# A change to a kernel

A Trainium2 kernel in raw Bass. Each change is traced through the code before it is run; then its result is given, and at the end why.

## The inputs

From the reference program:

~~~python
D_MODEL = 2048
BATCH = 1
SEQ = 256
DEPTH = 2
HEAD_DIM = 128
N_HEADS_A = D_MODEL // HEAD_DIM
N_KV_A = 4
ROT_DIM = HEAD_DIM // 4
IDX_HEADS = 16
IDX_DIM = 64
IDX_ROT = IDX_DIM // 4
TOPK_MAX = 256
N_HEADS_B = D_MODEL // HEAD_DIM
N_KV_B = 4
BLOCK_Q = 128
PLE_DIM = 256
ROPE_THETA = 500000.0
LN_EPS = 1e-5
N_A_LAYERS = DEPTH // 2
N_B_LAYERS = DEPTH - N_A_LAYERS
ALPHA = (2.0 * DEPTH) ** 0.25
BETA = (8.0 * DEPTH) ** -0.25
WIDTH_A = N_HEADS_A * HEAD_DIM
KVW_A = N_KV_A * HEAD_DIM
SPLITS_A = tuple(int(c) for c in np.cumsum([WIDTH_A, KVW_A, KVW_A, WIDTH_A, IDX_HEADS * IDX_DIM, IDX_DIM]))
COLS_A = WIDTH_A + 2 * KVW_A + WIDTH_A + IDX_HEADS * IDX_DIM + IDX_DIM + IDX_HEADS
WIDTH_B = N_HEADS_B * HEAD_DIM
KVW_B = N_KV_B * HEAD_DIM
DEPTH_2 = 1
MIX_WIDTH = D_MODEL
MLA_WIDTH = D_MODEL // 2
HGRN_WIDTH = MIX_WIDTH - MLA_WIDTH
MLA_HEADS = 8
MLA_V_DIM = MLA_WIDTH // MLA_HEADS
MLA_NOPE_DIM = 128
MLA_ROPE_DIM = 64
MLA_Q_RANK = D_MODEL // 4
N_MOD = 6
def setup_inputs(seed=0):
    out = dict(first_inputs(seed))
    for name, value in second_inputs(seed + 1).items():
        if name != "x":
            out[name + "_2"] = value
    return out
def setup_inputs(seed=0):
    import zlib
    import numpy as np
    out = dict(_drawn_inputs(seed))
    spreads = {}
    factors = {'b_mod_2': 3.718,
     'post_mix_g_2': 4.153,
     'pre_mlp_g_2': 4.052,
     'post_mlp_g_2': 4.531,
     'q_norm_g_2': 8.0,
     'kv_norm_g_2': 8.0,
     'hgrn_norm_g_2': 18.612,
     'hgrn_lb_logits_fwd_2': 4.75,
     'hgrn_lb_logits_bwd_2': 4.359}
    for name, (base, spread) in spreads.items():
        noise = np.random.default_rng([zlib.crc32(name.encode()), seed]).standard_normal(out[name].shape)
        drawn = base * np.exp(spread * noise) if base else spread * noise
        out[name] = __import__('jax').numpy.asarray(drawn.astype(out[name].dtype))
    for name, factor in factors.items():
        out[name] = (out[name] * factor).astype(out[name].dtype)
    return out
~~~

## The kernel

This version passes the check below. Parts that the changes do not touch are left out, as marked.

~~~python
from collections import defaultdict, namedtuple
from contextlib import ExitStack
import concourse.bass as bass
from concourse import mybir
F32 = mybir.dt.float32
F32R = mybir.dt.float32r
I32 = mybir.dt.int32
U8 = mybir.dt.uint8
ACT = mybir.ActivationFunctionType
ALU = mybir.AluOpType
AXX = mybir.AxisListType.X
P = 128
RB = 2
# ... lines 14 to 83 left out
    at, slots, counts, before = 0, [], [], []
# ... lines 85 to 95 left out
    return slots, counts, before, sorted((last[k], k) for k in range(4))
# ... lines 97 to 106 left out
class Lane:
# ... lines 108 to 110 left out
    def at(self, key="step"):
        return self.base.get(key, 0) + self.n[key]
# ... lines 113 to 120 left out
    def loop(self, count, per, body, first=0):
        if count == 1:
            body(first)
            return
        if count <= 0:
            return
        start = {k: self.at(k) for k in set(per) | set(self.n)}
        with self.eng.Fori(0, count) as i:
            self.base = {k: start[k] + i * per[k] if per.get(k) else start[k] for k in start}
            self.n = defaultdict(int)
            body(i + first if first else i)
            got = {k: n for k, n in self.n.items() if n}
            assert got == {k: n for k, n in per.items() if n}, f"a turn counts {got}"
        self.base = {}
        self.n = defaultdict(int, {k: start[k] + count * per.get(k, 0) for k in start})
def heads_three_deep(lane, per, turn, count, unroll):
# ... lines 137 to 146 left out
    lane.loop(turns, per, body)
# ... lines 148 to 152 left out
def crossed(x, half, flip=False):
# ... lines 154 to 156 left out
    return bass.AP(tensor=x.tensor, offset=x.offset + d, ap=[x.ap[0], [2 * half, x.ap[2][1] // (2 * half)], [plane + half, 2], [1, half]])
# ... lines 158 to 177 left out
def memory(nc, ctx, d, out):
# ... lines 179 to 183 left out
    def sem(name):
        return ctx.enter_context(nc.semaphore(name))
    arena = nc.alloc_sbuf_tensor("arena", [P, WORDS], F32)
    base = nc.lookup_mloc(arena).addr
    def at(name, word, shape, dt=F32):
        n = 1
        for x in shape[1:]:
            n *= x
        assert word + (n // 4 if dt == U8 else n) <= WORDS, (name, word + n)
        return nc.alloc_sbuf_tensor_at(name, shape, dt, offset=base + 4 * word)
    raw_words = 4 * 4 * 512
    raw_arena = nc.alloc_sbuf_tensor("raw", [P, 4, 2048], F32)
    raw_base = nc.lookup_mloc(raw_arena).addr
    m.raw = raw_arena
    def at_raw(name, word, shape, dt=F32):
        n = 1
        for x in shape[1:]:
            n *= x
        assert word + n <= raw_words, (name, word + n)
        return nc.alloc_sbuf_tensor_at(name, shape, dt, offset=raw_base + 4 * word)
    m.hi, m.lo = sb("w_high", [P, RING, 2048], F32R), sb("w_low", [P, RING, 2048], F32R)
    m.xh, m.xl = sb("x_high", [P, KT, T], F32R), sb("x_low", [P, KT, T], F32R)
    m.const = sb("const", [P, NCONST])
    m.ident, m.ones = m.const[:, C_IDENT:C_IDENT + P], m.const[:, C_ONES:C_ONES + P]
    m.tri, m.late, m.ge = (m.const[:, c:c + P] for c in (C_TRI, C_LATE, C_GE))
    m.cond = sb("cond_row", [P, D])
    m.modc = sb("mod_columns", [P, MOD_TILES])
    m.modr = sb("mod_rows", [64, P])
    m.brow = sb("mod_bias_rows", [64, P])
    m.m_krd = sb("m_k_rope_rows", [P, RB, P])
    m.cs = sb("cos_sin", [P, 2, RB, NROT])
    m.st = sb("stats", [P, RB, 4, 6])
    m.mv = sb("mean_var", [P, 2 * RB, 2])
    m.rstd = sb("rstd", [P, 2 * RB])
    m.msq = sb("mean_square", [P, 2 * RB])
    m.x_sq = sb("x_square_sums", [P, RB, 4])
    m.dummy = sb("credit_word", [P, 1])
    m.res = at("residual", 0, [P, RB, D])
    m.posi = at("positions_i", 4096, [P, 2 * RB], I32)
    m.posf = at("positions_f", 4104, [P, 2 * RB])
    m.ang = at("angles", 4112, [P, RB, NROT])
    m.turns = at("angle_turns", 4112 + 2 * NROT, [P, RB, NROT])
    m.rot = at("rotary_rates", 4112 + 4 * NROT, [P, NROT])
    m.x0t = at("x_t", 0, [P, KT, T])
    m.pa = at("proj_a", 4096, [P, RB, 6224])
    m.a_ikt = at("a_index_keys_t", 0, [P, T])
    m.a_ikd = at("a_index_keys_twice", 256, [P, RB, 2, IDX_D])
    m.a_bias = at("a_bias", 1024, [P, 384])
    m.a_bias0 = at("a_causal_bias", 1408, [P, 384])
# ... lines 233 to 241 stand in the diff
    m.a_qt = at("a_q_t", 16544, [P, 2, 2 * T])
    m.a_nm = at("a_neg_max", 3840, [P, NKV, RB, GROUP])
    m.a_sum = at("a_sum", 3872, [P, NKV, RB, GROUP])
    m.a_rs = at("a_inverse_sum", 3904, [P, NKV, RB, GROUP])
    m.row_g = at("row_g", 4096, [P, D])
    m.row_b = at("row_b", 6144, [P, D])
    m.ple_w = at("ple_w", 8192, [P, 2, D])
    m.ple_pt = at("ple_p_t", 12800, [P, 2, T])
    m.ple_s = at("ple_gate", 13312, [P, 2, RB, 512])
    m.pb = at("proj_b", 4096, [P, RB, 5120])
    m.b_kt = at("b_keys_t", 14336, [P, NKV, T])
    m.b_z11 = at("b_scores_11", 15360, [P, NH * HD])
    m.b_qt = at("b_q_t", 17408, [P, 2, 2 * T])
    m.c_g1 = at("c_row_gain", 4096, [P, D])
    m.c_sc = at("c_row_scale", 6144, [P, D])
    m.c_sh = at("c_row_shift", 15360, [P, D])
    m.c_h = at("c_normed", 10240, [P, RB, D])
    m.pf = at("proj_f", 0, [P, RB, 2048])
    m.pq = at("proj_hq", 4096, [P, RB, 1024])
    m.pg = at("proj_hg", 6144, [P, RB, 1024])
    m.pv = at("proj_hi", 8192, [P, RB, 1024])
    m.h_lf = at("h_log_f", 10240, [P, RB, 2048])
    m.h_l0 = at("h_bound_logits", 14336, [P, 2, 2, 1024])
    m.h_e = at("h_decay", 14336, [P, 2, 2, 4, T])
    m.h_t = at("h_one_minus", 20736, [P, RB, 512])
    m.h_at = at("h_weights_t", 20736, [P, 2, 4, P])
    m.h_lfh = at("h_log_f_high", 21760, [P, 2, RB, P], F32R)
    m.h_lfl = at("h_log_f_low", 22272, [P, 2, RB, P], F32R)
    m.m_rg = at("m_norm_rows", 23136, [P, QRANK + KVRANK])
    m.h_kt = at("h_k_t", 23904, [P, 2, T])
    m.h_qt = at("h_q_t", 24416, [P, T])
    m.h_ms = at("h_mean_sq", 24672, [P, RB, HH])
    m.h_r = at("h_rstd", 24688, [P, RB, HH])
    m.pm = at_raw("proj_mla", 3 * 2048, [P, RB, 832])
    m.h_ks = at_raw("h_k_sum", 3 * 2048 + 1664, [P, T])
    m.m_rope = at_raw("m_rope", 3 * 2048 + 1920, [P, 2, ROPE])
    m.h_kd = nc.alloc_sbuf_tensor_at("h_keys", [P, 2, 4, T], F32, offset=nc.lookup_mloc(m.cond).addr)
    m.mq = at("mla_q", 0, [P, RB, MH, 256])
    m.mkv = at("mla_kv", 10240, [P, RB, 2048])
# ... lines 281 to 316 left out
    m.res_d = nc.dram_tensor("residual_kept", (T, D), F32).ap()
    m.s_landed = [sem(f"quarter_landed_{j}") for j in range(4)]
    m.s_raw_used = sem("raw_used")
    m.s_w_high = sem("w_high")
    m.s_w_used = sem("w_used")
    m.s_x_high_ready = sem("x_high_ready")
    m.s_x_low_ready = sem("x_low_ready")
    m.s_y_ready = sem("y_ready")
    m.s_const_landed = sem("const_landed")
    m.s_cond_landed = sem("cond_landed")
    m.s_xt_landed = [sem(f"x_t_landed_{c}") for c in range(4)]
    m.s_x_landed = sem("x_landed")
    m.s_pos_landed = sem("pos_landed")
    m.s_rows_landed = sem("rows_landed")
    m.s_rows2_landed = sem("rows2_landed")
    m.s_gain_rows_landed = sem("gain_rows_landed")
    m.s_x_scale = sem("x_scale")
    m.s_x_gains = sem("x_gains")
    m.s_ple_landed = sem("ple_landed")
    m.s_res_stored = sem("res_stored")
    m.s_out_stored = sem("out_stored")
    m.s_cond_ready = sem("cond_ready")
    m.s_mod_turned = sem("mod_turned")
    m.s_mod_row = sem("mod_row")
    m.s_brow_landed = sem("brow_landed")
    m.s_mod_stored = sem("mod_stored")
    m.s_pool_step = sem("pool_step")
    m.s_act_step = sem("act_step")
    m.s_dve_step = sem("dve_step")
    m.s_pe_step = sem("pe_step")
    m.s_angles_ready = sem("angles_ready")
    m.s_sin_ready = sem("sin_ready")
    m.s_var_ready = sem("var_ready")
    m.s_std_ready = sem("std_ready")
    m.s_ple_full = sem("ple_full")
    m.s_ple_free = sem("ple_free")
    m.s_x4_ready = sem("x4_ready")
    m.s_mlp_done = sem("mlp_done")
    m.s_res2_landed = sem("res2_landed")
    m.s_a_ready = sem("a_ready")
# ... lines 357 to 363 stand in the diff
    m.s_a_relu = sem("a_relu")
    m.s_a_idx_done = sem("a_idx_done")
    m.s_a_roped = sem("a_roped")
    m.s_a_qtp = sem("a_qtp")
    m.s_a_qtc = sem("a_qtc")
    m.s_a_z = sem("a_z")
    m.s_a_zc = sem("a_z_copied")
    m.s_a_nmax = sem("a_nmax")
    m.s_a_p = sem("a_p")
    m.s_a_ptp = sem("a_ptp")
    m.s_a_ptc = sem("a_ptc")
    m.s_a_o = sem("a_o")
    m.s_a_ogr = sem("a_ogr")
    m.s_a_ogt = sem("a_ogt")
    m.s_a_xh = sem("a_xh")
    m.s_a_done = sem("a_done")
    m.s_b_k_t = sem("b_k_t")
    m.s_b_k_copied = sem("b_k_copied")
    m.s_b_qtp = sem("b_qtp")
    m.s_b_qtc = sem("b_qtc")
    m.s_b_z = sem("b_z")
    m.s_b_zc = sem("b_z_copied")
    m.s_b_abs = sem("b_abs")
    m.s_b_l = sem("b_l")
    m.s_b_spr = sem("b_softplus_ready")
    m.s_b_sfx = sem("b_sfx")
    m.s_b_a1 = sem("b_a1")
    m.s_b_ex = sem("b_ex")
    m.s_b_o = sem("b_o")
    m.s_b_ogr = sem("b_ogr")
    m.s_b_ogt = sem("b_ogt")
    m.s_b_xh = sem("b_xh")
    m.s_b_done = sem("b_done")
    m.s_m_ready = sem("m_ready")
    m.s_m_krt_t = sem("m_krt_t")
    m.s_m_krt_c = sem("m_krt_c")
    m.s_m_qtp = sem("m_qtp")
    m.s_m_qtc = sem("m_qtc")
    m.s_m_s = sem("m_s")
    m.s_m_nmax = sem("m_nmax")
# ... lines 404 to 410 left out
    m.s_m_done = sem("m_done")
# ... lines 412 to 465 left out
def logits(m, c):
    w = GROUP * HD
    return m.pa[:, 0, w * c:w * c + w].rearrange("p (h t) -> p h t", h=GROUP), m.a_l1[:, GROUP * c:GROUP * c + GROUP, :]
def sync_program(nc, sp, m, d, out):
    lane = Lane(sp, m.s_pe_step)
    def load_quarter(st, u, j, src):
        at = quarter_at(st, u, j)
# ... lines 473 to 480 left out
    def load_unit(name, u, after=()):
# ... lines 482 to 549 left out
    def unit_by_unit(name):
        for u in range(1 if name == "c_f" else 0, PLAN[name].units):
            load_unit(name, u)
            if (name, u) == ("c_f", 1):
                sp.wait_ge(m.s_w_used, 4 * PLAN["c_f"].g0 + 8)
                for dr in range(2):
                    bring(m.h_md_in[dr][:], d.spans[:, 9 * P * dr:9 * P * (dr + 1)].rearrange("p (b c) -> p b c", b=9), m.s_h_md_landed)
                for dr, lb in enumerate((d.lb_f, d.lb_b)):
                    for slot in range(2):
                        bring(m.h_l0[:, dr, slot, :], rows(lb[slot], 1024), m.s_h_rows)
    for name in ("c_f", "c_hq", "c_hi", "c_mla", "c_hg", "uq", "ukv"):
        unit_by_unit(name)
    sp.wait_ge(m.s_m_pmt, 3)
    unit_by_unit("c_oh")
    sp.wait_ge(m.s_h_am, 2 * HH)
    bring(m.cond[:], rows(d.c, D), m.s_cond_landed)
    unit_by_unit("c_om")
    def x_rows():
        sp.wait_ge(m.s_m_done, MH + 2)
        sp.wait_ge(m.s_mod_stored, 48)
        bring(m.x_ga[:], rows(m.mod_d[2 * D:3 * D], D), m.s_gain_rows_landed)
        bring(m.x_pg[:], rows(d.post_mix_g, D), m.s_gain_rows_landed)
        bring(m.x_g1[:], rows(d.pre_mlp_g, D), m.s_gain_rows_landed)
        bring(m.x_sc[:], rows(m.mod_d[4 * D:5 * D], D), m.s_gain_rows_landed)
        sp.wait_ge(m.s_res_stored, 16)
        bring(m.res[:], m.res_d.rearrange(tokens, p=P), m.s_res2_landed)
        bring(m.x_sh[:], rows(m.mod_d[3 * D:4 * D], D), m.s_rows2_landed)
    x_rows()
    mlp = PLAN["mlp"]
    for u in range(mlp.units):
        load_unit("mlp", u)
    sp.wait_ge(m.s_raw_used, RAW_LAST[0][0] + 5)
    sp.wait_ge(m.s_mod_stored, 64)
    bring(m.z_gm[:], rows(m.mod_d[5 * D:6 * D], D), m.s_rows2_landed)
    sp.wait_ge(m.s_raw_used, RAW_LAST[1][0] + 5)
    bring(m.z_pg[:], rows(d.post_mlp_g, D), m.s_rows2_landed)
    for c in range(4):
        sp.wait_ge(m.s_mlp_done, RB * c + RB)
        bring(out.rearrange(tokens, p=P)[:, :, 512 * c:512 * c + 512], m.res[:, :, 512 * c:512 * c + 512], m.s_out_stored)
    sp.wait_ge(m.s_out_stored, 64)
# ... lines 590 to 596 stand in the diff
            pool.wait_ge(credits[n - 1][0], 1)
        nc.gpsimd.memset(m.dummy[:], 0.0).then_inc(s, k)
# ... lines 599 to 611 stand in the diff
    pool.wait_ge(m.s_h_consts, 64)
    for rb in range(RB):
        pool.wait_ge(m.s_r_free[rb], 6)
        gate = m.pg[:, rb, :].rearrange("p (h e) -> p h e", h=HH)
        nc.gpsimd.tensor_tensor(gate, gate, m.h_ng[:].unsqueeze(1).broadcast_to((P, HH, HD)), ALU.mult).then_inc(m.s_h_gain, 1)
    pool.wait_ge(m.s_h_tr, HH)
    nc.gpsimd.memset(m.mq[:].rearrange("p r h e -> p (r h) e")[:, :, NOPE + ROPE:], 0.0).then_inc(m.s_m_pad, 1)
    pool.wait_ge(m.s_gain_rows_landed, 64)
    nc.gpsimd.tensor_tensor(m.x_pg[:], m.x_pg[:], m.x_ga[:], ALU.mult).then_inc(m.s_x_gains, 1)
    pool.wait_ge(m.s_x_scale, 1)
    nc.gpsimd.tensor_tensor(m.x_g1[:], m.x_g1[:], m.x_sc[:], ALU.mult).then_inc(m.s_x_gains, 1)
def scalar_program(nc, act, m, d):
    lane = Lane(act, m.s_act_step)
    def high(st, u, js=range(4), aside=None):
        n = st.kq * st.width
        for j in js:
            at = quarter_at(st, u, j)
            act.wait_ge(m.s_landed[RAW_SLOT[at]], 16 * RAW_COUNT[at])
            act.wait_ge(m.s_w_used, 4 * (st.g0 + u) + j + 5 - RING)
            act.activation(m.hi[:, slot(st, u, j), 0:n], m.raw[:, RAW_SLOT[at], 0:n], ACT.Copy).then_inc(m.s_w_high, 1)
            if aside:
                aside(j)
    def high_unit(name, u, js=range(4), aside=None):
        high(PLAN[name], u, js, aside)
    def product(st, i, k):
        act.wait_ge(m.s_w_used, 4 * (st.g0 + 2 * i + k) + 8)
        return m.g[:, 2 * k:2 * k + 2, 0:st.width]
    def mod_store(part, first, last):
        act.wait_ge(m.s_mod_row, part)
        act.dma_start(m.mod_d[P * first:P * last].rearrange("(c p) -> c p", p=P), m.modr[0:last - first, :]).then_inc(m.s_mod_stored, 16)
    def mod_bias(first, last):
        act.dma_start(m.brow[0:last - first, :], d.b_mod.rearrange("(c p) -> c p", p=P)[first:last, :]).then_inc(m.s_brow_landed, 16)
    def gemm(name, take, next_too=True, late=0, aside=None):
        st = PLAN[name]
        def by(u):
            return aside and (lambda j: aside(4 * u + j + 4 - RING))
        def turn(i):
            high_unit(name, 2 * i + 1, aside=by(2 * i))
            take(st, i, 0)
            high_unit(name, 2 * i + 2, aside=by(2 * i + 1))
# ... lines 652 to 657 left out
            if aside and late:
                for j in range(min(3, 4 - late), RING):
                    by(2 * i + 1)(j)
            take(st, i, 1)
            if next_too and not late:
                high_unit(st.next, 0, [3])
        gemm_turns(st, turn, tail)
    def keep(tile, col, func=ACT.Copy):
        def take(st, i, k):
            src = product(st, i, k)
            act.activation(tile[:, :, bass.ds(col + st.width * (2 * i + k), st.width)], src, func).then_inc(m.s_g_free[k], 1)
        return take
    def nothing(st, i, k):
        pass
    def high_columns(k0, uses):
        for q in range(uses):
            n = lane.n["T"]
            act.wait_ge(m.s_t_full[n % 2], n // 2 + 1)
            act.activation(m.xh[:, k0 + 2 * q:k0 + 2 * q + 2, :], m.t[:, n % 2, :].rearrange("p (k t) -> p k t", k=2), ACT.Copy)\
               .then_inc(m.s_x_high_ready, 1)
            lane.n["T"] += 1
    def std(n, columns=RB):
        act.wait_ge(m.s_var_ready, n)
        act.activation(m.rstd[:, 0:columns], m.msq[:, 0:columns], ACT.Sqrt).then_inc(m.s_std_ready, 1)
    for c in range(4):
        act.wait_ge(m.s_xt_landed[c], 16)
        act.activation(m.xh[:, 4 * c:4 * c + 4, :], m.x0t[:, 4 * c:4 * c + 4, :], ACT.Copy).then_inc(m.s_x_high_ready, 1)
        high_unit("a_idx", 0, [c])
    mod_bias(0, MODS_FIRST)
    act.wait_ge(m.s_cond_landed, 16)
    act.activation(m.cond[:], m.cond[:], ACT.Silu).then_inc(m.s_cond_ready, 1)
    act.wait_ge(m.s_angles_ready, 1)
    act.activation(m.cs[:, 0], m.turns[:], ACT.Sin).then_inc(m.s_sin_ready, 1)
    act.activation(m.cs[:, 1], m.ang[:], ACT.Sin).then_inc(m.s_sin_ready, 1)
    act.wait_ge(m.s_sin_ready, 2)
    gemm("a_idx", keep(m.pa, 5120))
    def index_aside(b):
        if b == KEYS_AT:
            act.wait_ge(m.s_a_ktp, 1)
# ... lines 697 to 702 stand in the diff
        t = b - DOTS_AT + 1
        if 0 <= t < IDX_PAIRS:
            act.wait_ge(m.s_a_iqt, t + 1)
            act.activation(m.a_iqt[:, t % 2], m.t[:, 0, 0:T], ACT.Copy).then_inc(m.s_a_iqc, 1)
    gemm("a_qkv", keep(m.pa, 0), aside=index_aside)
    def exps(c):
        act.wait_ge(m.s_a_nmax, c + 1)
        lg0, lg1 = logits(m, c)
        for hh in range(GROUP):
            for rb, x in enumerate((lg0[:, hh], lg1[:, hh])):
                act.activation(x, x, ACT.Exp, bias=m.a_nm[:, c, rb, hh:hh + 1], accum_out=m.a_sum[:, c, rb, hh:hh + 1]).then_inc(m.s_a_p, 1)
    def a_scores_aside(b):
        if b == A_KEYS_AT:
            act.wait_ge(m.s_a_ktp, 2)
            act.activation(m.a_kt[:].rearrange("p (a k) t -> p a (k t)", a=2), m.t[:], ACT.Copy).then_inc(m.s_a_k_copied, 1)
        t = b - A_DOTS_AT
        if 0 <= t < PAIRS:
            act.wait_ge(m.s_a_z, t + 1)
            for hh, bank in enumerate((m.t[:, 1], m.u[:, 1])):
                h = HD * (2 * t + hh)
                act.activation(m.pa[:, 0, h:h + HD], bank[:, 0:HD], ACT.Copy, scale=HD ** -0.5).then_inc(m.s_a_zc, 1)
                act.activation(m.a_l1[:, 2 * t + hh], bank[:, HD:3 * HD], ACT.Copy, scale=HD ** -0.5).then_inc(m.s_a_zc, 1)
        t = b - A_DOTS_AT + 1
        if 0 <= t < PAIRS:
            act.wait_ge(m.s_a_qtp, t + 1)
            act.activation(m.a_qt[:, t % 2], m.t[:, 0, :], ACT.Copy).then_inc(m.s_a_qtc, 1)
        if b >= A_DOTS_AT + 4 and (b - A_DOTS_AT) % 2 == 0:
            exps((b - A_DOTS_AT) // 2 - 2)
    gemm("a_gate", keep(m.pa, 3072, ACT.Silu), late=2, aside=a_scores_aside)
    high_unit("a_out", 0, [2])
    def head_high(bank, h):
        return act.activation(m.xh[:, bass.ds(h, 1), :].rearrange("p k t -> p (k t)"), m.t[:, bank, T:2 * T], ACT.Copy)
    def group_high(c, transposed, done):
        act.wait_ge(transposed, c + 1)
        act.activation(m.xh[:, GROUP * c:GROUP * c + GROUP, :].rearrange("p (a k) t -> p a (k t)", a=2), m.pairs[c % 2][:], ACT.Copy).then_inc(done, 1)
    def probs_copied(c):
        for n in range(3):
            i = 3 * c + n
            act.wait_ge(m.s_a_ptp, i + 1)
# ... lines 742 to 774 left out
    def scores_aside(b):
# ... lines 776 to 779 left out
        if 0 <= t < PAIRS:
            act.wait_ge(m.s_b_z, t + 1)
            for hh, bank in enumerate((m.t[:, 1], m.u[:, 1])):
                h = HD * (2 * t + hh)
# ... lines 784 to 977 left out
        for rb in range(RB):
# ... lines 979 to 1001 left out
        for rb in range(RB):
# ... lines 1003 to 1040 left out
def vector_program(nc, dve, m, d):
    lane = Lane(dve, m.s_dve_step)
    stt = dve.scalar_tensor_tensor
# ... lines 1044 to 1057 left out
    def mod_tile(tile, at):
        dve.wait_ge(m.s_landed[RAW_SLOT[at]], 16 * RAW_COUNT[at])
        w = m.raw[:, RAW_SLOT[at], :]
        stt(w, w, 1.0, m.cond[:], ALU.mult, ALU.mult, accum_out=m.modc[:, tile:tile + 1]).then_inc(m.s_raw_used, 1)
    def mod_rows(part, first, last):
# ... lines 1063 to 1066 left out
        dve.tensor_tensor(m.modr[0:n, :], m.u[0:n, 0, 0:P], m.brow[0:n, :], ALU.add).then_inc(m.s_mod_row, 1)
# ... lines 1068 to 1104 left out
    def rope(x, heads, half, rates, rb, tmp, out=None):
# ... lines 1106 to 1109 left out
        for c in range(2):
            lane.did(dve.tensor_tensor(by[c], halves, view[c], ALU.mult))
        lane.sync()
        lane.did(dve.tensor_tensor(out[:, :, 0:half], by[0][:, :, 0, :], by[1][:, :, 1, :], ALU.subtract))
        lane.link(dve.tensor_tensor(out[:, :, half:2 * half], by[1][:, :, 0, :], by[0][:, :, 1, :], ALU.add))
# ... lines 1115 to 1118 left out
        for rb in range(RB):
            lane.did(dve.bn_aggr(m.mv[:, rb, :], m.st[:, rb, 0:n_chunks, :]))
        lane.sync()
    def mean_square():
        mean, var = m.mv[:, 0:RB, 0], m.mv[:, 0:RB, 1]
        lane.link(dve.tensor_tensor(m.msq[:, 0:RB], mean, mean, ALU.mult))
        stt(m.msq[:, 0:RB], m.msq[:, 0:RB], RMS_EPS, var, ALU.add, ALU.add).then_inc(m.s_var_ready, 1)
# ... lines 1126 to 1131 left out
                low_unit(following, 0, [3 if c else 2])
            low_columns(4 * c, 2)
    for c in range(4):
        k = slice(4 * c, 4 * c + 4)
        dve.wait_ge(m.s_x_high_ready, c + 1)
        dve.tensor_tensor(m.xl[:, k, :], m.x0t[:, k, :], m.xh[:, k, :].bitcast(F32), ALU.subtract).then_inc(m.s_x_low_ready, 1)
        lane.n["xh"] += 1
        low_unit("a_idx", 0, [c])
    dve.wait_ge(m.s_pos_landed, 48)
    lane.link(dve.tensor_copy(m.posf[:], m.posi[:]))
    na = ROT_A + ROT_I
    for rb in range(RB):
        lane.did(dve.tensor_scalar(m.ang[:, rb, 0:na], m.rot[:, 0:na], m.posf[:, rb:rb + 1], None, ALU.mult))
        lane.did(dve.tensor_scalar(m.ang[:, rb, na:], m.rot[:, na:], m.posf[:, RB + rb:RB + rb + 1], None, ALU.mult))
    lane.sync()
    lane.link(dve.tensor_scalar(m.turns[:], m.ang[:], 0.15915494309189535, ROUND, ALU.mult, ALU.add))
    lane.link(dve.tensor_scalar(m.turns[:], m.turns[:], ROUND, None, ALU.subtract))
    for part in (TWO_PI_HI, TWO_PI_MID, TWO_PI_LO):
        lane.link(stt(m.ang[:], m.turns[:], -part, m.ang[:], ALU.mult, ALU.add))
    lane.link(dve.tensor_scalar(m.ang[:], m.ang[:], -3.1415925, 3.1415925, ALU.max, ALU.min))
    lane.link(stt(m.turns[:], m.ang[:], -1.0, m.ang[:], ALU.mult, ALU.max))
    dve.tensor_scalar(m.turns[:], m.turns[:], -1.0, 1.5707963267948966, ALU.mult, ALU.add).then_inc(m.s_angles_ready, 1)
    dve.wait_ge(m.s_cond_ready, 1)
    gemm("a_idx")
    products_kept("a_idx")
    dve.wait_ge(m.s_sin_ready, 2)
    for rb in range(RB):
        rope(m.pa[:, rb, 5120:5120 + (IDX_H + 1) * IDX_D].rearrange("p (h e) -> p h e", e=IDX_D)[:, :, 0:2 * ROT_I], IDX_H + 1, ROT_I, ROT_A, rb, m.a_rope)
    dve.wait_ge(m.s_const_landed, 16)
    dve.memset(m.a_bias0[:, P:T], 0.0)
    dve.tensor_copy(m.a_bias0[:, 0:P], m.tri)
    lane.link(dve.tensor_copy(m.a_bias0[:, T:384], m.tri))
    dve.tensor_copy(m.a_score[:], m.a_bias0[:]).then_inc(m.s_a_ready, 1)
    dve.wait_ge(m.s_a_ready, 1)
    blocks = (slice(0, P), slice(P, 384))
    def index_aside(b):
        t, k = b - DOTS_AT, (b - DOTS_AT) % 2
        if 0 <= t < IDX_PAIRS:
            dve.wait_ge(m.s_a_relu, 2 * t + 2)
# ... lines 1171 to 1183 stand in the diff
            lane.sync()
            for rb in range(RB):
                lane.did(dve.match_replace(m.a_score[:, blocks[rb]], m.a_top[:, rb, :], m.a_score[:, blocks[rb]], TAKEN))
            lane.sync()
        if b == BEST_AT + ROUNDS:
            lane.link(dve.tensor_scalar(m.a_bias[:], m.a_score[:], -2e38, NEG, ALU.is_gt, ALU.mult))
            lane.link(dve.tensor_tensor(m.a_bias[:], m.a_bias[:], m.a_bias0[:], ALU.add))
    gemm("a_qkv", aside=index_aside)
    products_kept("a_qkv")
    for rb in range(RB):
        rope(m.pa[:, rb, 0:(NH + NKV) * HD].rearrange("p (h e) -> p h e", e=HD)[:, :, 0:2 * ROT_A], NH + NKV, ROT_A, 0, rb, m.a_rope)
    dve.memset(m.a_nm[:], 0.0).then_inc(m.s_a_roped, 1)
    dve.wait_ge(m.s_a_roped, 1)
    def biased(c):
        dve.wait_ge(m.s_a_zc, 4 * (2 * c + 2))
        lg0, lg1 = logits(m, c)
        for lg, first, last in ((lg0, 0, P), (lg1, P, 384)):
            lane.did(dve.tensor_tensor(lg, lg, m.a_bias[:, first:last].unsqueeze(1).broadcast_to((P, GROUP, last - first)), ALU.add))
        lane.sync()
        lane.did(dve.tensor_reduce(m.a_nm[:, c, 0], lg0, AXX, ALU.max, negate=True))
        dve.tensor_reduce(m.a_nm[:, c, 1], lg1, AXX, ALU.max, negate=True).then_inc(m.s_a_nmax, 1)
    def a_scores_aside(b):
        if 2 <= b - A_DOTS_AT <= 2 * NKV and (b - A_DOTS_AT) % 2 == 0:
            biased((b - A_DOTS_AT) // 2 - 1)
    gemm("a_gate", late=2, aside=a_scores_aside)
    low_unit("a_out", 0, [2])
    def head_low(bank, h):
        xl, xh = (x[:, bass.ds(h, 1), :].rearrange("p k t -> p (k t)") for x in (m.xl, m.xh))
        return dve.tensor_tensor(xl, m.t[:, bank, T:2 * T], xh.bitcast(F32), ALU.subtract)
    def group_low(c, high_ready, done):
        dve.wait_ge(high_ready, c + 1)
        xl, xh = (x[:, GROUP * c:GROUP * c + GROUP, :].rearrange("p (a k) t -> p a (k t)", a=2) for x in (m.xl, m.xh))
        dve.tensor_tensor(xl, m.pairs[c % 2][:], xh.bitcast(F32), ALU.subtract).then_inc(done, 1)
    def a_gated(c):
        dve.wait_ge(m.s_a_p, 2 * GROUP * (c + 1))
        lane.link(dve.reciprocal(m.a_rs[:, c], m.a_sum[:, c]))
        dve.wait_ge(m.s_a_o, c + 1)
        for hh in range(GROUP):
            h, g = slice(HD * hh, HD * hh + HD), 3072 + HD * (GROUP * c + hh)
            for rb in range(RB):
                ins = stt(m.a_og[:, c % 2, rb, h], m.pairs[c % 2][:, rb, h], m.a_rs[:, c, rb, hh:hh + 1], m.pa[:, rb, g:g + HD], ALU.mult, ALU.mult)
                if (hh, rb) != (GROUP - 1, RB - 1):
# ... lines 1226 to 1237 left out
    def norm_and_embed(name_out, name_ple, layer):
        def add(st, i, k):
# ... lines 1240 to 1243 left out
            stt(m.res[:, :, chunk(u)], m.res[:, :, chunk(u)], ALPHA, m.g[:, 2 * k:2 * k + 2, :], ALU.mult, ALU.add).then_inc(m.s_g_free[k], 1)
# ... lines 1245 to 1247 left out
        gemm(name_out, add, late=2)
        lane.sync()
        spread(4)
        dve.tensor_scalar(m.msq[:, 0:RB], m.mv[:, 0:RB, 1], LN_EPS, None, ALU.add).then_inc(m.s_var_ready, 1)
        dve.wait_ge(m.s_rows_landed, 32 * (layer + 1))
        inverse_std(layer + 1)
        def layer_normed(c):
            x = [m.res[:, rb, chunk(c)] for rb in range(RB)]
            for rb in range(RB):
                lane.did(stt(x[rb], x[rb], m.mv[:, rb, 0:1], m.row_g[:, chunk(c)], ALU.subtract, ALU.mult))
            lane.sync()
            for rb in range(RB):
                stt(x[rb], x[rb], m.rstd[:, rb:rb + 1], m.row_b[:, chunk(c)], ALU.mult, ALU.add).then_inc(m.s_y_ready, 1)
# ... lines 1261 to 1263 left out
        def embed(st, i, k):
# ... lines 1265 to 1269 left out
            if (layer, u) == (1, 2):
                dve.wait_ge(m.s_rows2_landed, 48)
                lane.did(stt(m.c_g1[:], m.c_sc[:], 1.0, m.c_g1[:], ALU.add, ALU.mult))
            dve.wait_ge(m.s_g_free[k], s + 2)
            dve.wait_ge(m.s_ple_full, 4 * layer + u + 1)
            dve.tensor_tensor(m.ple_s[:, k], m.ple_s[:, k], m.u[:], ALU.mult).then_inc(m.s_ple_free, 1)
            dve.wait_ge(m.s_ple_free, 4 * layer + u + 2)
            ins = dve.tensor_tensor(x, x, m.ple_s[:, k], ALU.add)
# ... lines 1278 to 1293 left out
    def masked(c):
        dve.wait_ge(m.s_b_zc, 4 * (2 * c + 2))
        z01, z2 = scores(m, c)
        for z in (z01[:, 0], z2):
            z = z.rearrange("p (h t) -> p h t", h=GROUP)
            lane.did(dve.tensor_tensor(z, z, m.late.unsqueeze(1).broadcast_to((P, GROUP, P)), ALU.add))
        lane.sync()
    def magnitudes(c):
        for out, z in zip((m.b_sp[c], m.b_sp2[c]), scores(m, c)):
            stt(out[:], z, -1.0, z, ALU.mult, ALU.min).then_inc(m.s_b_abs, 1)
    def softplus(c):
        dve.wait_ge(m.s_b_l, 2 * c + 2)
        for out, z in zip((m.b_sp[c], m.b_sp2[c]), scores(m, c)):
            stt(out[:], z, 0.0, out[:], ALU.max, ALU.add).then_inc(m.s_b_spr, 1)
# ... lines 1308 to 1312 left out
    def gate_group(c):
        dve.wait_ge(m.s_b_o, c + 1)
        g = 3072 + GROUP * HD * c
        dve.tensor_tensor(m.b_og[:, c % 2], m.pairs[c % 2][:], m.pb[:, :, g:g + GROUP * HD], ALU.mult).then_inc(m.s_b_ogr, 1)
# ... lines 1317 to 1349 left out
    def normed(x, gain, shift, out, following):
        def scaled(c):
            for rb in range(RB):
                lane.did(stt(out[:, rb, chunk(c)], x[:, rb, chunk(c)], m.rstd[:, rb:rb + 1], gain[:, chunk(c)], ALU.mult, ALU.mult))
            lane.sync()
            o = out[:, :, chunk(c)]
            dve.tensor_tensor(o, o, shift[:, chunk(c)].unsqueeze(1).broadcast_to((P, RB, 512)), ALU.add).then_inc(m.s_y_ready, 1)
# ... lines 1357 to 1363 left out
    def forget_gates(u):
# ... lines 1365 to 1368 left out
        lane.link(dve.tensor_scalar(m.h_t[:], f, -1.0, 1.0, ALU.mult, ALU.add))
        lane.link(dve.tensor_tensor(m.h_t[:], m.h_t[:], bound, ALU.mult))
        dve.tensor_tensor(f, f, m.h_t[:], ALU.add).then_inc(m.s_h_fr, 1)
# ... lines 1372 to 1400 left out
    def decayed(h, group):
        dve.wait_ge(m.s_h_ex, 4 * h + 2 * group + 2)
        for l in range(4):
# ... lines 1404 to 1406 left out
            lane.did(dve.tensor_tensor(keys, crossed(m.h_kt[:], half), crossed(e, half), ALU.mult))
            ins = dve.tensor_tensor(crossed(e, half, True), queries, crossed(e, half, True), ALU.mult)
# ... lines 1409 to 1415 left out
    def heads_slot(n):
# ... lines 1417 to 1425 left out
        if h < HH and s == 0:
            dve.wait_ge(m.s_h_k1, h + 1)
            dve.tensor_tensor(m.h_ks[:], m.h_kt[:, 0], m.h_kt[:, 1], ALU.add).then_inc(m.s_h_kc, 1)
# ... lines 1429 to 1444 left out
    def mla_norm(n):
        if n == MLA_STD_SLOT - 1:
# ... lines 1447 to 1456 left out
            lane.link(dve.tensor_tensor(m.msq[:], m.mv[:, :, 0], m.mv[:, :, 0], ALU.mult))
            stt(m.msq[:], m.msq[:], RMS_EPS, m.mv[:, :, 1], ALU.add, ALU.add).then_inc(m.s_var_ready, 1)
        if n == MLA_STD_SLOT + 1:
            inverse_std(4, 2 * RB)
            for s, n0 in parts:
                for rb in range(RB):
                    ins = stt(m.pm[:, rb, s], m.pm[:, rb, s], m.rstd[:, n0 + rb:n0 + rb + 1], m.m_rg[:, s], ALU.mult, ALU.mult)
# ... lines 1464 to 1489 left out
    def h_mean_squares(heads, n):
        dve.wait_ge(m.s_h_sq, RB * n)
        dve.tensor_scalar(m.h_ms[:, :, heads], m.h_ms[:, :, heads], 1.0 / HD, RMS_EPS, ALU.mult, ALU.add).then_inc(m.s_h_ms1, 1)
# ... lines 1493 to 1495 left out
    def h_normed(first, last):
        for h in range(first, last):
            e = slice(HD * h, HD * h + HD)
            for rb in range(RB):
                ins = stt(m.pq[:, rb, e], m.pq[:, rb, e], m.h_r[:, rb, h:h + 1], m.pg[:, rb, e], ALU.mult, ALU.mult)
# ... lines 1501 to 1525 left out
    for rb in range(RB):
# ... lines 1527 to 1533 left out
    def mla_slot(n):
        h, odd = divmod(n - MLA_FIRST_SLOT, 2)
        if 0 <= h < MH and odd:
            dve.wait_ge(m.s_m_s, h + 1)
            lane.link(dve.tensor_reduce(m.m_nm[:, h % 2], m.t[:, 1, :].rearrange("p (r s) -> p r s", r=RB), AXX, ALU.max, negate=True))
            dve.tensor_scalar(m.m_nm[:, h % 2], m.m_nm[:, h % 2], mscale, None, ALU.mult).then_inc(m.s_m_nmax, 1)
        if 0 <= h - 1 < MH and odd:
# ... lines 1541 to 1544 left out
            for rb in range(RB):
                ins = dve.tensor_scalar(m.m_og[:, rb], m.u[:, 1, P * rb:P * rb + P], m.m_rs[:, c % 2, rb:rb + 1], None, ALU.mult)
# ... lines 1547 to 1549 left out
        if 0 <= h - 2 < MH and not odd:
            c = h - 2
            dve.wait_ge(m.s_m_xh, c + 1)
            dve.tensor_tensor(m.xl[:, c, :], m.u[:, 1, T:2 * T], m.xh[:, c, :].bitcast(F32), ALU.subtract).then_inc(m.s_m_done, 1)
# ... lines 1554 to 1561 left out
    def add_mix(b):
# ... lines 1563 to 1565 left out
        dve.tensor_tensor(x, x, m.g[:, 2 * k:2 * k + 2, :], ALU.add).then_inc(m.s_g_free[k], 1)
# ... lines 1567 to 1589 left out
    def mix_gain(c):
        x = m.mix[:, :, chunk(c)]
        lane.did(dve.tensor_tensor(x, x, m.x_pg[:, chunk(c)].unsqueeze(1).broadcast_to((P, RB, 512)), ALU.mult))
# ... lines 1593 to 1608 left out
    for c in range(4):
        for rb in range(RB):
            x = m.res[:, rb, chunk(c)]
            stt(x, m.mix[:, rb, chunk(c)], m.rstd[:, rb:rb + 1], x, ALU.mult, ALU.add).then_inc(m.s_x_added, 1)
    low_unit("mlp", 0, [1])
    dve.wait_ge(m.s_x_sq, 2 * 4)
    lane.link(dve.tensor_reduce(m.msq[:, 0:RB], m.x_sq[:], AXX, ALU.add))
    dve.tensor_scalar(m.msq[:, 0:RB], m.msq[:, 0:RB], 1.0 / D, RMS_EPS, ALU.mult, ALU.add).then_inc(m.s_var_ready, 1)
# ... lines 1617 to 1630 left out
    def hidden_quarter(q, last):
        for k in range(8):
# ... lines 1633 to 1644 left out
            if k >= 4:
                if last and k == 7:
                    dve.wait_ge(m.s_rows2_landed, 96)
                    lane.link(dve.tensor_tensor(m.z_pg[:], m.z_pg[:], m.z_gm[:], ALU.mult))
# ... lines 1649 to 1653 left out
                ins = dve.tensor_tensor(y, y, products, ALU.add) if q else dve.tensor_copy(y, products)
# ... lines 1655 to 1659 left out
    def gain_chunk(c):
        y = m.y[:, :, chunk(c)]
        lane.did(dve.tensor_tensor(y, y, m.z_pg[:, chunk(c)].unsqueeze(1).broadcast_to((P, RB, 512)), ALU.mult))
# ... lines 1663 to 1669 left out
    for c in range(4):
        for rb in range(RB):
            x = m.res[:, rb, chunk(c)]
            stt(x, m.y[:, rb, chunk(c)], m.rstd[:, rb:rb + 1], x, ALU.mult, ALU.add).then_inc(m.s_mlp_done, 1)
def tensor_program(nc, pe, m, d):
    lane = Lane(pe, m.s_pe_step)
# ... lines 1676 to 1694 left out
    def gemm(name, after=None, first=None, aside=None):
# ... lines 1696 to 1714 left out
    def blocks(b, src):
# ... lines 1716 to 1719 left out
    def columns(x, uses, y_total=0, per_chunk=0):
        base = lane.n["y"]
        for q in range(uses):
# ... lines 1723 to 1725 left out
            blocks(b, lambda kt, rb: x[:, rb, T * q + P * kt:T * q + P * kt + P])
        lane.n["y"] += y_total
    def arriving(x, y_total, per_chunk):
        def go(st):
            n, y = lane.n["T"], lane.n["y"]
            pe.wait_ge(m.s_g_free[0], st.s0 // 2 + 1)
            def arrive(c):
                if per_chunk:
                    pe.wait_ge(m.s_y_ready, y + per_chunk * (c + 1))
                for q in (2 * c, 2 * c + 1):
                    blocks(bank_for_columns(), lambda kt, rb: x[:, rb, T * q + P * kt:T * q + P * kt + P])
# ... lines 1737 to 1739 left out
                    pe.wait_ge(m.s_t_free[b], (n + 2 * c + 2 + 1 - b) // 2 + 1)
                quarter(st, 0, c, 0, 4 * c, c == 0, c == 3, middle=(lambda: arrive(c + 1)) if c < 3 else None)
            lane.n["y"] += y_total
        return go
    def columns_split():
        n = lane.n["T"]
        for b in range(2):
            pe.wait_ge(m.s_t_free[b], (n + 1 - b) // 2 + 1)
    def pieces(dst, src, n, sem):
        for a in range(n):
            ins = pe.transpose(dst(a), src(a), m.ident)
        ins.then_inc(sem, 1)
    def first_columns(st):
        pe.wait_ge(m.s_g_free[0], st.s0 // 2 + 1)
        for j in range(4):
            pe.wait_ge(m.s_x_low_ready, j + 1)
            quarter(st, 0, j, 0, 4 * j, j == 0, j == 3)
    gemm("a_idx", None, first_columns)
    pe.wait_ge(m.s_const_landed, 16)
    def keys(src, col0, banks):
        for kv in range(NKV):
            for rb in range(RB):
                c = T * (kv % 2) + P * rb
                ins = pe.transpose(banks[:, kv // 2, c:c + P], src[:, rb, col0 + HD * kv:col0 + HD * kv + HD], m.ident)
        return ins
    def index_aside(b):
        if b == KEYS_AT:
            pe.wait_ge(m.s_a_ready, 1)
            pe.wait_ge(m.s_a_k_t, 2)
            pieces(lambda rb: m.u[:, 1, P * rb:P * rb + P], lambda rb: m.a_ikd[:, rb].rearrange("p a e -> p (a e)"), RB, m.s_a_ktp)
        t = b - DOTS_AT
        if 0 <= t < IDX_PAIRS:
            pe.wait_ge(m.s_a_iqc, t + 1)
            if t:
                pe.wait_ge(m.s_a_relu, 2 * t)
            for hh, bank in enumerate((m.t[:, 1], m.u[:, 1])):
                e = slice(IDX_D * hh, IDX_D * hh + IDX_D)
                pe.matmul(bank[:, 0:P], m.a_iqt[e, t % 2, 0:P], m.a_ikt[e, 0:P], start=True, stop=True)
                ins = pe.matmul(bank[:, P:384], m.a_iqt[e, t % 2, P:T], m.a_ikt[e, :], start=True, stop=True)
# ... lines 1779 to 1788 stand in the diff
            pe.wait_ge(m.s_a_relu, 2 * IDX_PAIRS)
            pe.wait_ge(m.s_a_roped, 1)
            keys(m.pa, 2048, m.t).then_inc(m.s_a_ktp, 1)
        t = b - A_DOTS_AT
        if 0 <= t < PAIRS:
            pe.wait_ge(m.s_a_qtc, t + 1)
            if t:
                pe.wait_ge(m.s_a_zc, 4 * t)
            for hh, bank in enumerate((m.t[:, 1], m.u[:, 1])):
                kv, q = (2 * t + hh) // GROUP, m.a_qt[:, t % 2, T * hh:T * hh + T]
                pe.matmul(bank[:, 0:P], q[:, 0:P], m.a_kt[:, kv, 0:P], start=True, stop=True)
                ins = pe.matmul(bank[:, P:384], q[:, P:T], m.a_kt[:, kv, :], start=True, stop=True)
            ins.then_inc(m.s_a_z, 1)
        t = b - A_DOTS_AT + 1
        if 0 <= t < PAIRS:
            if t == 0:
                pe.wait_ge(m.s_a_k_copied, 2)
            query_pieces(m.pa, 0, t, m.s_a_qtp)
    def query_pieces(proj, q0, t, transposed):
        def src(a):
            q = q0 + HD * (2 * t + a // 2)
            return proj[:, a % 2, q:q + HD]
        pieces(lambda a: m.t[:, 0, P * a:P * a + P], src, 4, transposed)
    gemm("a_gate", aside=a_scores_aside)
    gate = PLAN["a_gate"]
    def probs_transposed(c):
        pe.wait_ge(m.s_a_p, 2 * GROUP * (c + 1))
        lg0, lg1 = logits(m, c)
        for n, (lg, first) in enumerate(((lg0, 0), (lg1, 0), (lg1, P))):
            i = 3 * c + n
            if i < 4:
                pe.wait_ge(m.s_g_free[i // 2], (gate.s0 + gate.units) // 2 + 1)
            else:
                pe.wait_ge(m.s_a_ptc, i - 3)
            pieces(lambda hh: m.g[:, i % 4, P * hh:P * hh + P], lambda hh: lg[:, hh, first:first + P], GROUP, m.s_a_ptp)
    def attend_group(c, probs, v, ready, split, done):
        pe.wait_ge(*ready)
        if c >= 2:
            pe.wait_ge(split, c - 1)
        banks = m.pairs[c % 2]
        for hh in range(GROUP):
            h = slice(HD * hh, HD * hh + HD)
# ... lines 1831 to 1834 left out
    def group_columns(c, og, gated, transposed):
        pe.wait_ge(gated, c + 1)
        pieces(lambda a: m.pairs[c % 2][:, a // 4, P * (a % 4):P * (a % 4) + P],
               lambda a: og[:, c % 2, a % 2, HD * (a // 2):HD * (a // 2) + HD], 2 * GROUP, transposed)
    def a_attend(c):
        v = [m.pa[:, s, 2560 + HD * c:2560 + HD * c + HD] for s in range(RB)]
# ... lines 1841 to 1862 left out
    def norm_and_embed(name_out, name_ple, layer, first):
        gemm(name_out, None, first)
        pe.wait_ge(m.s_ple_landed, 32 * (layer + 1))
        def embed(u):
            pe.wait_ge(m.s_ple_free, 4 * layer + u + 1)
            for rb in range(RB):
                for k in range(2):
                    ins = pe.matmul(m.u[:, rb, :], m.ple_pt[:, k, P * rb:P * rb + P], m.ple_w[:, k, bass.ds(512 * u, 512)],
# ... lines 1871 to 1882 left out
    pe.wait_ge(m.s_ple_free, 5)
    mod_turn(0, MODS_FIRST)
    kvq = PLAN["b_kvq"]
    def scores_aside(b):
# ... lines 1887 to 1892 left out
        if 0 <= t < PAIRS:
# ... lines 1894 to 1896 left out
            for hh, bank in enumerate((m.t[:, 1], m.u[:, 1])):
                kv, q = (2 * t + hh) // GROUP, m.b_qt[:, t % 2, T * hh:T * hh + T]
# ... lines 1899 to 1942 left out
    pe.wait_ge(m.s_ple_free, 9)
# ... lines 1944 to 1971 left out
    def heads_slot(n):
        h, s = divmod(n, 6)
        p = h - 1
        if h < HH and s == 0:
# ... lines 1976 to 1981 left out
            pieces(lambda a: m.u[:, 1, P * a:P * a + P], lambda a: m.pf[:, a % 2, 1024 * (a // 2) + HD * h:1024 * (a // 2) + HD * h + HD], 4, m.s_h_tr)
# ... lines 1983 to 2062 left out
    for rb in range(RB):
# ... lines 2064 to 2069 left out
    def head_columns(q):
        pe.wait_ge(m.s_y_ready, h_y + q + 1)
        blocks(bank_for_columns(), lambda kt, rb: m.pq[:, rb, T * q + P * kt:T * q + P * kt + P])
# ... lines 2073 to 2090 left out
    def mla_slot(n):
        if n == 0:
# ... lines 2093 to 2097 left out
            pieces(lambda rb: m.u[:, 1, P * rb:P * rb + P], lambda rb: m.m_krd[:, rb], RB, m.s_m_krt_t)
            for c, bank in enumerate((m.t[:, 0], m.t[:, 1], m.u[:, 0], m.u[:, 1])):
                if c == 3:
                    pe.wait_ge(m.s_m_krt_c, 1)
                pieces(lambda a: bank[:, P * a:P * a + P],
                       lambda a: m.mkv[:, a % 2, (NOPE + VD) * (2 * c + a // 2):(NOPE + VD) * (2 * c + a // 2) + NOPE], 4, m.s_m_ktp)
        h, odd = divmod(n - MLA_FIRST_SLOT, 2)
        if 0 <= h < MH and not odd:
            pe.wait_ge(m.s_m_ktc, 4)
            pieces(lambda a: m.t[:, 0, P * a:P * a + P], lambda a: m.mq[:, a % 2, h, P * (a // 2):P * (a // 2) + P], 4, m.s_m_qtp)
        if 0 <= h - 1 < MH and not odd:
            pe.wait_ge(m.s_m_p, 2 * h)
            pieces(lambda a: m.u[:, 0, P * a:P * a + P], lambda a: m.m_lg[:, a // 2, P * (a % 2):P * (a % 2) + P], 4, m.s_m_ptp)
        if 0 <= h - 2 < MH and not odd:
            pe.wait_ge(m.s_m_ogr, h - 1)
            pieces(lambda rb: m.u[:, 1, T + P * rb:T + P * rb + P], lambda rb: m.m_og[:, rb], RB, m.s_m_ogt)
# ... lines 2114 to 2120 left out
        if 0 <= h - 1 < MH and odd:
            c = h - 1
            pe.wait_ge(m.s_m_ptc, c + 1)
            if c:
                pe.wait_ge(m.s_m_done, c + 2)
# ... lines 2126 to 2139 left out
        for rb in range(RB):
# ... lines 2141 to 2145 left out
    for b in range(8):
# ... lines 2147 to 2149 left out
        if j == 0:
            pe.wait_ge(m.s_m_done, 4 + 4 * u + 2)
        pe.wait_ge(m.s_raw_used, quarter_at(om, u, j) + 5)
        for rb in range(RB):
# ... lines 2154 to 2161 left out
    def hidden_columns(q, k):
        pe.wait_ge(m.s_g_free[k % 2], mlp.s0 // 2 + 4 * q + k // 2 + 2)
        for half in range(2):
            b = (t0 + half) % 2
            pe.wait_ge(m.s_t_free[b], (t0 + half) // 2 + 4 * q + k + 1)
            blocks(b, lambda kt, rb: m.ur[:, k % 2, rb, T * half + P * kt:T * half + P * kt + P])
# ... lines 2168 to 2213 left out
def packed(inputs):
# ... lines 2215 to 2218 left out
    def pieces(w, width):
        k = w.reshape(w.shape[0] // P, P, 4, width).transpose(2, 1, 0, 3)
        return k.reshape(1, 4, P, -1)
# ... lines 2222 to 2225 left out
    out = {
# ... lines 2227 to 2233 left out
        "uq": pieces(inputs["w_uq_2"][0], 384), "ukv": pieces(inputs["w_ukv_2"][0], 512),
# ... lines 2235 to 2290 left out
~~~

## The check

Each version is built for the chip and then run in the instruction-level simulator with its race detector on. The run must end, and the outputs must be finite and agree with the reference within bounds. A version can fail by a data race, a semaphore race, a deadlock, NaN or inf, wrong values, a read of memory that it has not written, or a refusal by the build. The simulator fills memory that was never written with NaN and refuses most reads of bytes that still belong to an earlier tile. The race detector takes semaphore waits and drains, with what follows from them, as order. Queue order serves between TensorE's matmuls and transposes, except in the row-tile case below; on another engine it does not order a compute instruction's write after an earlier compute instruction's read, whatever the distance. It also counts as data races, when nothing orders them, two engines on one PSUM bank and 32-partition quadrant, reads included; two matmuls from different row tiles of one tiling mode into one bank and quadrant; and two Pool instructions in which different Q7 cores both read or both write the same 16 partitions, the cores being counted from each operand's start partition. A wait on an engine's compute instruction covers its earlier compute instructions. Most reads of SBUF or PSUM bytes last written under another tensor's name are refused, padding included.

## Change 1, to the kernel above

~~~diff
--- before.py
+++ after.py
@@ -233,9 +233,7 @@
     m.a_score = at("a_index_score", 1792, [P, 384])
     m.a_top = at("a_top8", 2176, [P, 2, 8])
     m.a_rope = at("a_rope", 2192, [P, 2, 20 * 2 * ROT_A])
-    m.a_iqs = at("a_index_q", 2192, [P, 2, RB, P])
     m.a_iqt = at("a_index_q_t", 2704, [P, 2, T])
-    m.a_iws = at("a_index_w", 16544, [P, 2, RB, 2])
     m.a_rl = at("a_index_relu", 16552, [P, 2, 2, 384])
     m.a_kt = at("a_keys_t", 0, [P, NKV, T])
     m.a_l1 = at("a_logits_1", 18432, [P, NH, 2 * HD])
@@ -357,7 +355,6 @@
     m.s_a_k_t = sem("a_k_t")
     m.s_a_ktp = sem("a_ktp")
     m.s_a_k_copied = sem("a_k_copied")
-    m.s_a_iq = sem("a_iq")
     m.s_a_iqt = sem("a_iqt")
     m.s_a_iqc = sem("a_iqc")
     m.s_a_dots = sem("a_dots")
@@ -590,7 +587,7 @@
 def pool_program(nc, pool, m, d):
     lane = Lane(pool, m.s_pool_step)
     credits = [(m.s_raw_used, 4), (m.s_w_used, 4), (m.s_mod_stored, 16),
-               (m.s_m_done, 2), (m.s_a_idx_done, 2), (m.s_ple_free, 1)]
+               (m.s_m_done, 2), (m.s_ple_free, 1)]
     credits += [(s, 1) for s in m.s_g_free + m.s_t_free]
     for n, (s, k) in enumerate(credits):
         if n:
@@ -599,13 +596,6 @@
     pool.wait_ge(m.s_a_ready, 1)
     nc.gpsimd.tensor_copy(m.a_ikd[:, :, 0, :], m.pa[:, :, 6144:6208]).then_inc(m.s_a_k_t, 1)
     nc.gpsimd.tensor_copy(m.a_ikd[:, :, 1, :], m.pa[:, :, 6144:6208]).then_inc(m.s_a_k_t, 1)
-    def index_pair(i):
-        for k in range(2):
-            t = 2 * i + k
-            pool.wait_ge(m.s_a_idx_done, t + 1)
-            nc.gpsimd.tensor_copy(m.a_iws[:, k], m.pa[:, :, bass.ds(6208 + 2 * t, 2)]).then_inc(m.s_a_iq, 1)
-            nc.gpsimd.tensor_copy(m.a_iqs[:, k], m.pa[:, :, bass.ds(5120 + P * t, P)]).then_inc(m.s_a_iq, 1)
-    lane.loop(4, {}, index_pair)
     pool.wait_ge(m.s_h_md_landed, 32)
     for dr in range(2):
         nc.gpsimd.tensor_copy(m.h_md[:, dr], m.h_md_in[dr][:]).then_inc(m.s_h_md, 1)
@@ -697,6 +687,8 @@
             act.activation(m.a_ikt[:], m.u[:, 1, 0:T], ACT.Copy).then_inc(m.s_a_k_copied, 1)
         t = b - DOTS_AT
         if 0 <= t < IDX_PAIRS:
+            if t >= 2:
+                act.wait_ge(m.s_a_idx_done, t - 1)
             for hh, bank in enumerate((m.t[:, 1, 0:384], m.u[:, 1, 0:384])):
                 act.wait_ge(m.s_a_dots, t + 1)
                 act.activation(m.a_rl[:, t % 2, hh], bank, ACT.Relu, scale=IDX_D ** -0.5 * IDX_H ** -0.5).then_inc(m.s_a_relu, 1)
@@ -1171,13 +1163,13 @@
             for hh in range(2):
                 for rb in range(RB):
                     s = m.a_score[:, blocks[rb]]
-                    ins = stt(s, m.a_rl[:, k, hh, blocks[rb]], m.a_iws[:, k, rb, hh:hh + 1], s, ALU.mult, ALU.add)
+                    ins = stt(s, m.a_rl[:, k, hh, blocks[rb]], m.pa[:, rb, 6208 + 2 * t + hh:6209 + 2 * t + hh], s, ALU.mult, ALU.add)
                     if (hh, rb) != (1, 1):
                         lane.did(ins)
                 if hh == 0:
                     lane.sync()
             ins.then_inc(m.s_a_idx_done, 1)
-            dve.wait_ge(m.s_a_idx_done, t + 3)
+            dve.wait_ge(m.s_a_idx_done, t + 1)
         if BEST_AT <= b < BEST_AT + ROUNDS:
             for rb in range(RB):
                 lane.did(dve.max(m.a_top[:, rb, :], m.a_score[:, blocks[rb]]))
@@ -1779,10 +1771,9 @@
             ins.then_inc(m.s_a_dots, 1)
         t = b - DOTS_AT + 1
         if 0 <= t < IDX_PAIRS:
-            pe.wait_ge(m.s_a_iq, 2 * t + 2)
             if t == 0:
                 pe.wait_ge(m.s_a_k_copied, 1)
-            pieces(lambda rb: m.t[:, 0, P * rb:P * rb + P], lambda rb: m.a_iqs[:, t % 2, rb], RB, m.s_a_iqt)
+            pieces(lambda rb: m.t[:, 0, P * rb:P * rb + P], lambda rb: m.pa[:, rb, 5120 + P * t:5120 + P * t + P], RB, m.s_a_iqt)
     gemm("a_qkv", aside=index_aside)
     def a_scores_aside(b):
         if b == A_KEYS_AT:
~~~

### Trace

1. The hunks, in order.
 - Allocation: tensors `a_iqs` (word 2192, 512 words) and `a_iws` (word 16544, 8 words) go.
 - Semaphores: `s_a_iq` goes.
 - Pool credits: `(m.s_a_idx_done, 2)` leaves the list.
 - Pool body: `index_pair` and its loop go, with their waits `s_a_idx_done >= t + 1`.
 - ACT `index_aside`: for `t >= 2`, a new wait `s_a_idx_done >= t - 1` before the relu writes of `a_rl[:, t % 2]`.
 - DVE `index_aside`: the scalar operand becomes `m.pa[:, rb, 6208 + 2t + hh : +1]`, and the self-wait becomes `t + 1`.
 - PE `index_aside`: the wait on `s_a_iq` goes, and the transposes read `m.pa[:, rb, 5120 + 128t : +128]` into `m.t[:, 0]`.

2. Allocation. `pa` starts at word 4096 with 2 x 6224 words, so it ends at 16544. `a_rl` starts at 16552 with 1536 words and ends at 18088. Nothing moves, and the eight words between are unused in this phase. Nothing grows, so no space question arises. No printed line of the new text names `a_iqs`, `a_iws` or `s_a_iq`.

3. Columns. `IDX_H * IDX_D` is 16 x 64 = 1024, so queries occupy `pa` columns 5120 to 6143, the key 6144 to 6207 and the weights 6208 to 6223. The former Pool copies took `bass.ds(5120 + P * t, P)` and `bass.ds(6208 + 2 * t, 2)`.
 - t=0: 5120:5248, weights 6208 and 6209.
 - t=4: 5632:5760, weights 6216 and 6217.
 - t=7: 6016:6144, weights 6222 and 6223.
 The last weight slice ends at 6224, the row's end. Values and head pairing are the same.

4. Does PE read `pa` after its writers? The writers are ACT `keep(m.pa, 5120)` and the DVE rope on columns 5120:6208. DVE runs `products_kept("a_idx")`, ropes, then signals on `tensor_copy(m.a_score...)...then_inc(m.s_a_ready, 1)`. That increment covers earlier DVE instructions. PE waits `s_a_ready >= 1` in its `KEYS_AT` branch. At t=0 PE also waits `s_a_k_copied >= 1`. ACT raises that only after `s_a_ktp >= 1`, which PE itself raises after the `s_a_ready` wait. So every direct query read follows the rope. The body of `products_kept` is left out. However, the removed Pool reads learned of ACT's writes only through `s_a_ready`, that is through DVE, so the check's earlier pass depended on DVE already knowing them.

5. Does DVE read the weights after ACT wrote them? Columns 6208:6224 are not roped. DVE is the engine that supplied this order to Pool, as step 4 found, and the reads stand later in DVE's own program. The operand is a [P, 1] fp32 slice starting at partition 0. The Trainium skill's VectorE page allows a per-partition pointer scalar read from SBUF. All inputs and the output start in quadrant 0, so its two-quadrant hang warning does not apply.

6. Can later writes reach these columns during the phase? `keep(m.pa, 0)` for `a_qkv` covers 3072 columns, ending at 3071. `a_gate` writes 3072 to 5119. The second rope covers (16 + 4) x 128 = 2560 columns from 0. Neither range meets 5120 and up. Pool's key copies only read 6144:6208.

7. `a_rl` has two slots. Formerly, reuse was ordered through Pool: its wait passed after pair t-2, then went on to PE and ACT. Is the direct wait strong enough? With the credit gone, completing pair n brings `s_a_idx_done` to n + 1. Writing slot t % 2 needs pair t-2 finished, value t-1.
 - t=0 and t=1: fresh slots, no wait needed.
 - t=2: wait 1, pair 0 complete.
 - t=4: wait 3, pair 2 complete.
 - t=7: wait 6, pair 5 complete.
 The increment sits on the last of the four `stt` and covers the earlier three. Both relus follow the wait. The overwrite is ordered.

8. DVE's self-wait: the increment for t gives t + 1, and the wait asks for t + 1: 1 at t=0, 5 at t=4, 8 at t=7. The old t + 3 was this plus the credit of 2. The next pair's accumulation into `a_score`, and later `dve.max`, therefore follow completed writes. Only DVE raises the semaphore now, so no mixed increments can meet either wait.

9. `m.t[:, 0]`: with `s_a_iq` gone, what keeps PE from overwriting bank 0 while ACT copies pair t? In one aside call PE first runs dots t behind `pe.wait_ge(m.s_a_iqc, t + 1)`, then transposes t+1. `s_a_iqc = t + 1` is raised by ACT's copy of pair t out of bank 0. For t+1 = 1, 4, 7 the values are 1, 4, 7. Overwrite and same-bank access are ordered. At t=0 no printed earlier work uses `m.t` bank 0 before this.

10. `a_iqt[:, t % 2]`: could ACT overwrite it while PE reads pair t-2? ACT waits `s_a_iqt >= t + 1`, raised on the transpose of t, which PE issues after dots t-1 and dots t-2. A wait on an engine's compute instruction covers its earlier compute instructions, so this closes without Pool.

11. The dots banks `m.t[:, 1]` and `m.u[:, 1]` keep their waits, `s_a_relu >= 2 * t`. The first head's rows 0-63 and the second's rows 64-127 go to different banks, so no new row-tile meeting appears. `a_rope` at 2192 overlaps `a_iqt` at 2704. The second rope comes after DVE has waited `s_a_relu >= 16`, which implies all dots are done.

12. Can the new ACT wait form a cycle? At t=2 it needs DVE's pair 0. That needs relu pair 0, two asides earlier in ACT's order. The old chain already required pair t-2 before the transpose for t, hence before relu t, so the new edge is no stricter than an order that formerly held. PE's dots t-1 themselves wait on `s_a_iqc` and `s_a_relu` from earlier pairs. The positions of DVE's asides inside its gemm are left out, but the dependency on pair t-2 is not new.

13. Pool: the credit chain now goes from `s_m_done` straight to `s_ple_free`, each memset still waiting on the previous credit, so the `m.dummy` writes stay ordered. After the two key copies Pool reaches `s_h_md_landed >= 32`. Those DMAs are issued only after `s_w_used` reaches `4 * g0 + 8` of `c_f`, long after the index phase. The early arrival just parks Pool.

14. Later reuse: `a_qt` at 16544 overlaps `a_rl`. ACT writes it after `s_a_qtp`, which PE raises after `s_a_k_copied >= 2`. That follows `s_a_ktp >= 2`, before which PE waited `s_a_roped`, raised by DVE after its last `a_rl` read. `ple_w` at 8192 to 12288 overlaps `pa` gate columns that live longer than the index queries. The DMA's own wait line is left out. PE's query reads reach DVE through `s_a_iqt`, `s_a_iqc`, `s_a_dots` and `s_a_relu`, so an order after DVE's gating includes them.

15. Weighing: no fault was found. The riskiest new access is ACT's reuse of `a_rl`, closed by `act.wait_ge(m.s_a_idx_done, t - 1)`. Next is PE's direct read of `pa`, closed by `s_a_ready`. What remains is an unseen wait on `s_a_idx_done` that would still count the credit; no printed line has one. The forecast is a pass.

Verdict before the run: it passes the check (chance of passing: 93 in 100).

### Result

The version passed the check. It also gave the right result on a Trainium2 chip.

## Why change 1 passed

A near version failed with a data race:

~~~text
RaceCondition: Single-core race (core 0)
WRITE(a_index_relu_65) without proper synchronization with prior op READ(a_index_relu_65) which is DVE instruction #61, but this WRITE is only synchronized with DVE instructions through #58.
[cut]
~~~

From that version to this one:

~~~diff
--- before.py
+++ after.py
@@ -688,4 +688,6 @@
         t = b - DOTS_AT
         if 0 <= t < IDX_PAIRS:
+            if t >= 2:
+                act.wait_ge(m.s_a_idx_done, t - 1)
             for hh, bank in enumerate((m.t[:, 1, 0:384], m.u[:, 1, 0:384])):
                 act.wait_ge(m.s_a_dots, t + 1)
~~~

The place most easily broken is slot reuse in `a_rl`. ACT's relu for pair t writes `a_rl[:, t % 2]`, which DVE's `stt` read for pair t-2. Before the change, Pool's `pool.wait_ge(m.s_a_idx_done, t + 1)`, with a credit of 2, meant pair t-2 was done; PE waited on Pool's `s_a_iq`, and ACT on PE. The change removes that whole chain, because PE now reads `m.pa` directly. The remaining `s_a_iqt`, `s_a_iqc` and `s_a_dots` waits do not themselves wait for DVE's accumulation of pair t-2; in the near version, whatever order ACT gains from DVE by other waits stops, by the message, at DVE #58.

The added `act.wait_ge(m.s_a_idx_done, t - 1)` replaces it. Without the credit, the semaphore is t-1 once pair t-2 is complete: 1 before relu 2, 6 before relu 7. The increment sits on the last of the four `stt`, and a wait on an engine's compute instruction covers its earlier compute instructions.

The near version lacks exactly these two lines. Its message names a write to `a_index_relu` against a DVE read, #61, with the writer synchronized only through DVE #58. The writer is likely the relu of a later pair on the same slot. The rule, that only a wait or what follows from it orders two engines, comes from the check and the message; the architecture page likewise says engines synchronize only through semaphores.

The trace in hindsight. Step 7 decided it: the slot reuse and the values 1, 3, 6 recount correctly, and the near run confirms that nothing else orders that write. Step 8 also holds: with the credit of 2 gone, t + 1 replaces t + 3. Step 4 rested partly on the left-out body of `products_kept`, step 12 on the unprinted aside positions in DVE's gemm, and step 14 on an unprinted DMA wait; step 15 left open an unseen wait on `s_a_idx_done`. The simulator pass settles these doubts for the simulator's check, and the chip run gave the right result.

To carry over. When a copying engine is removed from a chain, list the buffer reuses that its waits ordered for other engines, and check that each still has a direct wait or a remaining chain of waits, with values recomputed without the removed credit.
